# A change to a kernel

A Trainium2 kernel in raw Bass. Each change is traced through the code before it is run; then its result is given, and at the end why.

## The inputs

From the reference program:

~~~python
D_MODEL = 1024
BATCH = 1
SEQ = 256
DEPTH = 2
MLA_HEADS = 6
MLA_Q_RANK = 384
MLA_KV_RANK = 256
MLA_NOPE = 64
MLA_ROPE = 32
MLA_QK = MLA_NOPE + MLA_ROPE
MLA_V = 64
DIFF_HEADS = 4
DIFF_QK = 64
DIFF_V = 2 * DIFF_QK
GQA_HEADS = 6
GQA_KV_HEADS = 2
GQA_GROUP = GQA_HEADS // GQA_KV_HEADS
GQA_DIM = 64
GRID_W = 64
Q_BLOCK = 128
ROPE_THETA = 10000.0
EPS = 1e-6
FFN_HIDDEN = -(-(8 * D_MODEL) // (3 * 256)) * 256
IN_SIZES = [
    MLA_Q_RANK, MLA_KV_RANK, MLA_ROPE,
    DIFF_HEADS * 2 * DIFF_QK, DIFF_HEADS * 2 * DIFF_QK, DIFF_HEADS * DIFF_V,
    GQA_HEADS * GQA_DIM, GQA_KV_HEADS * GQA_DIM, GQA_KV_HEADS * GQA_DIM,
]
IN_WIDTH = sum(IN_SIZES)
IN_OFFSETS = [int(v) for v in np.cumsum(IN_SIZES)[:-1]]
MIX_WIDTH = MLA_HEADS * MLA_V + DIFF_HEADS * DIFF_V + GQA_HEADS * GQA_DIM
HEAD_DIM = 64
NA_HEADS = 8
NA_WIDTH = NA_HEADS * HEAD_DIM
NA_KH_MAX = 8
NA_KW = 16
NA_QCOLS = 16
NA_KCOLS = NA_QCOLS + NA_KW
SW_HEADS = 8
SW_KV_HEADS = 2
SW_WINDOW = 128
def setup_inputs(seed=0):
    out = dict(first_inputs(seed))
    for name, value in second_inputs(seed + 1).items():
        if name != "x":
            out[name + "_2"] = value
    return out
def setup_inputs(seed=0):
    import zlib
    import numpy as np
    out = dict(_drawn_inputs(seed))
    spreads = {}
    factors = {'mla_q_norm': 8.0,
     'mla_kv_norm': 8.0,
     'mla_q_gain': 8.0,
     'mla_k_gain': 8.0,
     'diff_q_gain': 4.109,
     'diff_k_gain': 3.832,
     'diff_out_gain': 4.325,
     'gqa_q_gain': 8.0,
     'gqa_k_gain': 8.0,
     'ffn_norm': 3.022,
     'emb_ln_g_2': 7.748,
     'emb_ln_b_2': 7.743,
     'b_gate_2': 34.288,
     'na_rpb_2': 8.0,
     'sw_sink_2': 64.0}
    for name, (base, spread) in spreads.items():
        noise = np.random.default_rng([zlib.crc32(name.encode()), seed]).standard_normal(out[name].shape)
        drawn = base * np.exp(spread * noise) if base else spread * noise
        out[name] = __import__('jax').numpy.asarray(drawn.astype(out[name].dtype))
    for name, factor in factors.items():
        out[name] = (out[name] * factor).astype(out[name].dtype)
    return out
~~~

## The kernel

This version passes the check below. Parts that the changes do not touch are left out, as marked.

~~~python
import math
from contextlib import ExitStack
import numpy as np
import concourse.bass as bass
from concourse import mybir
F32 = mybir.dt.float32
F32R = mybir.dt.float32r
I32 = mybir.dt.int32
U32 = mybir.dt.uint32
ALU = mybir.AluOpType
ACT = mybir.ActivationFunctionType
AX = mybir.AxisListType
P = 128
S = 256
TB = S // P
D = 1024
KD = D // P
LAYERS = 2
EPS = 1e-6
SMALL = 864
XW = 12
LN_EPS = 1e-5
ALPHA = (2 * LAYERS) ** 0.25
MH, MQR, MKVR, MNOPE, MROPE, MV = 6, 384, 256, 64, 32, 64
MQK = MNOPE + MROPE
DH, DQ = 4, 64
DV = 2 * DQ
GH, GKV, GD = 6, 2, 64
C_CQ, C_CKV = 0, MQR
C_KR = C_CKV + MKVR
C_DQ = C_KR + MROPE
C_DK = C_DQ + 2 * DH * DQ
C_GQ = C_DK + 2 * DH * DQ
C_GK = C_GQ + GH * GD
C_GV = C_GK + GKV * GD
C_DV = C_GV + GKV * GD
W_IN1 = C_DV + DH * DV
MIX = MH * MV + DH * DV + GH * GD
O_ORDER = [3, 4, 5, 6, 0, 1, 2, 7, 8, 9]
FF1 = 2816
HD = 64
NH, SH, SKV = 8, 8, 2
W_NA = NH * HD
W_QKV2 = 3 * W_NA + SH * HD + 2 * SKV * HD
C_QS = 3 * W_NA
C_KS = C_QS + SH * HD
C_VS = C_KS + SKV * HD
ROT = HD // 4
# ... lines 49 to 60 left out
def chunks_in1():
    return [(C_CQ, MQR), (C_CKV, MKVR + MROPE), (C_DQ, 2 * DH * DQ), (C_DK, 2 * DH * DQ), (C_DV, DH * DV),
# ... lines 63 to 80 left out
TOTAL = MOE_AT + NE * H_EXP
assert 2 * H_EXP % PERIOD == 0 and MOE_AT % 2 == 0 and TOTAL % 2 == 0
SOURCES = LAYERS * (4 + 8) + 4
LEAD = AHEAD
def mixer2_at(l):
    return LAYERS * H_L1 + l * (H_MIX2 + H_FF1)
def stream_order():
    order = list(range(TOTAL))
    late = sum(halves_of(w) for _, w in chunks_in1()[4:])
    for l in range(LAYERS):
        a = l * H_L1 + H_IN1 - late
        b = l * H_L1 + H_IN1 + H_UQ + H_UKV
        n = H_UQ + H_UKV
        order[a:b] = list(range(b - H_UKV, b)) + list(range(b - n, b - H_UKV)) + list(range(a, b - n))
        order[b:b + H_O] = [b + k for k in O_ORDER]
    for l in range(LAYERS):
        a = mixer2_at(l)
        order[a:a + 12] = list(range(a + 8, a + 12)) + list(range(a, a + 8))
    for x in range(1, NE):
        a = MOE_AT + x * H_EXP
        order[a - 2:a + 4] = [a, a + 1, a + 2, a + 3, a - 2, a - 1]
    return order
A_H = 0
A_QA = A_H + TB * W_IN1
A_KV = A_QA + TB * MH * MQK
# ... lines 106 to 112 stand in the diff
B_H = 0
B_G = B_H + TB * W_H2
B_SS = B_G + TB * 2 * D
JUNK = TB * W_QKV2
N_QK2 = NH + SH // 2 + SKV
assert N_QK2 <= N_QK
N_MAP1 = 2 * DH + GH + MH
N_MAP2 = NH + SH
B_BT = B_SS + 2 * TB * S
NBT = 5
N_RS = 84
B_T = B_BT + NBT * TB * S
assert JUNK + TB * D <= B_SS
E_SIL = 0
E_HH = E_SIL + TB * FC
E_S = E_HH + TB * FC
E_XT = JUNK + TB * D
ROPEW = 2 * (MQK + DQ + GD)
F_MQ, F_MK, F_DQ, F_DK, F_GQ, F_GK = 0, MQK, 2 * MQK, 2 * MQK + DQ, 2 * MQK + 2 * DQ, 2 * MQK + 2 * DQ + GD
R_G, R_GS, R_OG, R_LAM = 0, ROPEW, 2 * ROPEW, 2 * ROPEW + DV
ROWV = R_LAM + 4 * DQ
CG_ATTN, CG_FFN, CG_Q, CG_KV = 0, KD, 2 * KD, 2 * KD + MQR // P
CGW = CG_KV + MKVR // P
def pool_halves():
    own = set()
# ... lines 138 to 160 left out
def wait(e, sem, value):
    if not isinstance(value, int) or value > 0:
        e.wait_ge(sem, value)
class Stream:
    def __init__(self):
        self.s, self.periods = 0, 0
    def half(self, d=0):
        s = self.s + d
        return s, self.periods
    def done(self, d=0):
        return self.periods * PERIOD + (self.s + d + 1)
def build(nc, A):
    ctx = ExitStack()
    with ctx:
        def sb(name, shape, dt=F32):
            return ctx.enter_context(nc.sbuf_tensor(name, shape, dt))
        def sem(name):
            return ctx.enter_context(nc.semaphore(name))
        raw = sb("raw", [P, RAW, HALF])
        w_hi = sb("w_hi", [P, SPLIT, HALF], F32R)
        w_lo = sb("w_lo", [P, SPLIT, HALF], F32R)
        X = sb("X", [P, TB, D])
        KX = MIX // P
        x_hi = sb("x_hi", [P, KX, S], F32R)
        x_lo = sb("x_lo", [P, KX, S], F32R)
        O = sb("O", [P, TB, MIX])
        arena_at = nc.sbuf_base
        arena = sb("arena", [P, max(A_END, B_T)])
        halves_at = nc.alloc_sbuf_tensor_at("tokens", [P, 2, TB, D], F32R, offset=arena_at + 4 * E_XT)
# ... lines 190 to 196 stand in the diff
        ident = sb("ident", [P, P])
        colg = sb("colg", [P, LAYERS, CGW])
        bcol = sb("bcol", [P, N_GATE])
        rw = sb("rw", [P, KD, 2 * NE], F32R)
        flag = sb("flag", [P, 8], I32)
        idx = sb("idx", [P, TB, 8], U32)
        bank = [ctx.enter_context(nc.psum_tensor(f"bank{i}", [P, 512], F32)) for i in range(8)]
        XS = O[:, :, 0:D]
        H = arena[:, A_H:A_QA].rearrange("p (t n) -> p t n", t=TB)
        QA = arena[:, A_QA:A_KV].rearrange("p (t n) -> p t n", t=TB)
        KV = arena[:, A_KV:A_KA].rearrange("p (t n) -> p t n", t=TB)
        KA = arena[:, A_KA:A_MLA].rearrange("p (t n) -> p t n", t=TB)
        H2 = arena[:, B_H:B_G].rearrange("p (t n) -> p t n", t=TB)
        GT = arena[:, B_G:B_SS].rearrange("p (b n) -> p b n", n=S)
        SS = arena[:, B_SS:B_BT].rearrange("p (b t n) -> p b t n", b=2, t=TB)
        BT = arena[:, B_BT:B_T].rearrange("p (b t n) -> p b t n", b=NBT, t=TB)
        OT_hi, OT_lo = qk_t[:, 0:2 * N_NA, :], qk_l[:, 0:2 * N_NA, :]
        junk = arena[:, JUNK:JUNK + TB * D].rearrange("p (t n) -> p t n", t=TB)
        SIL = arena[:, E_SIL:E_HH].rearrange("p (t n) -> p t n", t=TB)
        HH = arena[:, E_HH:E_S].rearrange("p (t n) -> p t n", t=TB)
        SE = arena[:, E_S:E_S + TB * P].rearrange("p (t n) -> p t n", t=TB)
        YE_hi = qk_t[:, 0:D // S, :].rearrange("p b n -> p (b n)")
        YE_lo = qk_t[:, D // S:2 * D // S, :].rearrange("p b n -> p (b n)")
        SET = qk_t[:, 2 * D // S:2 * D // S + 4, :]
        XT = [halves_at[:, i, :, :] for i in range(2)]
        SE2 = picks_at[:, :, :]
        x_sets = [(x_hi, x_lo), (qk_l[:, 0:KD, :], qk_l[:, KD:2 * KD, :])]
        sum_bank = [bank[1], bank[3], bank[6], bank[7]]
        CT = tab[:, 0:TB * ROPEW].rearrange("p (t n) -> p t n", t=TB)
# ... lines 226 to 236 stand in the diff
            at[0] += n
            assert at[0] <= SMALL
            return small[:, at[0] - n:at[0]]
        half_c = sm(64)
        ms, rs = sm(N_RS), sm(N_RS)
        ssx, ssk = sm(2), sm(2)
        mx, negm, psum_, rsum, esink = sm(8), sm(8), sm(8), sm(8), sm(8)
        lamv, lame, nlam = sm(2), sm(2), sm(1)
        sinkb, nsinkb = sm(8), sm(8)
        zero, nrs = sm(1), sm(N_RS)
        sx, negmu, msx, rsx = sm(4), sm(2), sm(2), sm(2)
        rotc, rots = sm(TB * ROT), sm(TB * ROT)
        lg, m8, ixf = sm(16), sm(16), sm(16)
        dv, ev, w0, w1 = sm(2), sm(2), sm(2), sm(2)
        CW, POS = sm(2 * XW), sm(2 * XW)
        MSK = sm(16)
        oh0, oh1, tmp8 = sm(16), sm(16), sm(16)
        cntm = sm(8)
        cw_in, cw_slot, cw_pair = sm(4), sm(4), sm(4)
        og_col = sm(1)
        eps_c = sm(1)
        kr1, kr2 = sm(TB * MROPE), sm(TB * MROPE)
        iota8 = sm(8)
        iota = sb("iota", [P, S])
        tri, ones = tab[:, 2 * D:2 * D + P], tab[:, 2 * D + P:2 * D + 2 * P]
        router = sb("router", [P, KD, NE])
        raw_in = [sem(f"raw_in{i}") for i in range(RAW)]
        hi_done = sem("hi_done")
        lo_done = sem("lo_done")
        lo_pool = sem("lo_pool")
        w_used = sem("w_used")
        c_in = sem("c_in")
        x_in, first_in = sem("x_in"), sem("first_in")
        tab_in = sem("tab_in")
# ... lines 271 to 277 left out
        dve_step = sem("dve_step")
# ... lines 279 to 296 left out
        s_full = sem("s_full")
        mx_done = sem("mx_done")
        p_ready = sem("p_ready")
        pt_full = sem("pt_full")
# ... lines 301 to 341 left out
        def split_hi(e, st, d):
# ... lines 343 to 345 left out
            wait(e, w_used, st.done(d) - SPLIT)
# ... lines 347 to 398 left out
        def tp_stage(E, src, blocks, k0, gain=None, parts=1, banks=(4, 5, 6, 7), between=None):
            e = E.e
            E.pairs = (blocks + 1) // 2
            for b0 in range(0, blocks, 2):
# ... lines 403 to 406 left out
                if E.kind == "pe":
                    wait(e, tp_lo, E.tp.at(1 - len(banks)))
                    for b in range(nb):
                        for tb in range(TB):
                            i = e.transpose(pb[:, b * S + tb * P:b * S + (tb + 1) * P],
                                            src[:, tb, (b0 + b) * P:(b0 + b + 1) * P], ident[:, :])
# ... lines 413 to 446 left out
        def need_rs(E, n=None):
# ... lines 448 to 453 left out
        def row_scale(E, eps):
            if E.kind == "pool":
                e = E.e
                e.wait_ge(sq_done, E.xr.at(1))
                e.tensor_scalar(msx, ssx, 1.0 / D, eps, ALU.mult, ALU.add).then_inc(msx_done, 1)
# ... lines 459 to 463 left out
        def norm_transposes(E, gain, banks, first=False):
# ... lines 465 to 467 left out
        def gemm_cols(E, width, evac_act, evac_dve, fresh=False, aside=None, kn=KD, b=None):
# ... lines 469 to 474 left out
            if E.kind == "pe":
                wait(e, acc_act, E.acc.at(1 - 2))
                wait(e, acc_dve, E.acc.at(1 - 2))
# ... lines 478 to 500 left out
        def gemm_rows(E, nh, k0, b0=0):
# ... lines 502 to 513 left out
        def scalar_rows(E, fn, b0=0):
# ... lines 515 to 521 left out
        def over_heads(tab4, n):
            return tab4.unsqueeze(2).to_broadcast([P, TB, n, tab4.shape[2]])
        def scales(at, n, d):
            return rs[:, at:at + TB * n].rearrange("p (t h) -> p t h", t=TB).unsqueeze(3).to_broadcast([P, TB, n, d])
# ... lines 526 to 534 left out
        def sums(E, at, n, d, y):
            E.link(E.e.tensor_reduce(ms[:, at:at + TB * n], y.rearrange("p (m d) -> p m d", d=d), AX.X, ALU.add))
        def mean(E, at, n, d, whole):
            a, b = (1.0, EPS * d) if whole else (1.0 / d, EPS)
            return E.e.tensor_scalar(ms[:, at:at + n], ms[:, at:at + n], a, b, ALU.mult, ALU.add)
# ... lines 540 to 552 left out
        def unit(E, bk, dst, srcs, w=P, scale=1.0, gains=None, lag=1):
# ... lines 554 to 558 left out
            if E.kind == "pe":
                wait(e, qk_lo, E.qk.at(1 - lag))
                for b, src in enumerate(srcs):
                    for tb in range(TB):
                        i = e.transpose(pb[:, b * S + tb * P:b * S + (tb + 1) * P], src(tb), ident[:, :])
# ... lines 564 to 583 left out
                E.b2 = E.qk.at()
        def attention(E, maps, aside, act_copies=False, units=None, lag=1):
            e = E.e
            M = len(maps)
            O_BANK = bank[3]
            def by_act(m):
                return act_copies or m % 2 == 0
            def copied(m):
                n = sum(by_act(j) == by_act(m) for j in range(m + 1))
                return (pt_act, E.pa.at(n)) if by_act(m) else (pt_dve, E.pd.at(n))
            def copy(m):
                g = E.map.at(m)
                e.wait_ge(pt_full, g + 1)
                wait(e, o_full, g + 1 - 2)
                src = bank[2][:, :].rearrange("p (k n) -> p k n", k=TB)
                if E.kind == "act":
                    nc.scalar.copy(PT[:, m % 2, :, :], src).then_inc(pt_act, 1)
                else:
                    e.tensor_copy(PT[:, m % 2, :, :], src).then_inc(pt_dve, 1)
            values = E.acc.at()
            for step in range(M + lag + 1):
                m = step - lag
                if 0 <= m < M and E.kind == "act" and by_act(m):
                    copy(m)
                m = step
                if m < M:
                    a = maps[m]
                    g = E.map.at(m)
                    sc2 = slice(2 * (m % 4), 2 * (m % 4) + 2)
                    pair = a.get("pair")
                    if E.kind == "pe" and pair != 1:
                        two = maps[m:m + 2] if pair == 0 else [a]
                        for x in two:
                            e.wait_ge(qk_lo, x["ready"]())
                        if m == 0:
                            wait(e, acc_dve, values)
                        wait(e, mx_done, g if pair == 0 else g - 1)
                        for tb in range(TB):
                            t = slice(tb * P, (tb + 1) * P)
                            for part in range(3):
                                for n, x in enumerate(two):
                                    (qb, q0, q1), (kb, k0, k1) = x["q"], x["k"]
                                    q = (qk_l if part == 2 else qk_t)[q0:q1, qb, t]
                                    k = (qk_l if part == 1 else qk_t)[k0:k1, kb, :]
                                    i = e.matmul(bank[(m + n) % 2][:, tb * S:(tb + 1) * S], q, k,
# ... lines 629 to 651 stand in the diff
                m = step - lag
                if 0 <= m < M:
                    g = E.map.at(m)
                    tbk = bank[2]
                    if E.kind == "pe":
                        e.wait_ge(p_ready, g + 1)
                        if m:
                            e.wait_ge(*copied(m - 1))
                        wait(e, qk_lo, E.b2)
# ... lines 661 to 667 stand in the diff
                m = step - lag - 1
                if 0 <= m < M:
                    a = maps[m]
                    g = E.map.at(m)
                    w = a["width"]
                    ob = O_BANK
                    sc2 = slice(2 * (m % 4), 2 * (m % 4) + 2)
                    if E.kind == "pe":
                        if m == 0:
                            wait(e, acc_act, values)
                            wait(e, acc_dve, values)
                        e.wait_ge(*copied(m))
                        wait(e, o_done, g)
                        for tb in range(TB):
                            for kb in range(TB):
                                i = e.matmul(ob[:, tb * w:(tb + 1) * w], PT[:, m % 2, kb, tb * P:(tb + 1) * P],
                                             a["v"](kb), start=kb == 0, stop=kb == TB - 1)
                        i.then_inc(o_full, 1)
                    if E.kind == "dve":
                        e.wait_ge(p_ready, g + 1)
                        E.link(e.reciprocal(rsum[:, sc2], psum_[:, sc2]))
                        if a.get("minus"):
                            E.link(e.tensor_scalar(rsum[:, sc2], rsum[:, sc2], nlam[:, 0:1], None, ALU.mult))
                        e.wait_ge(o_full, g + 1)
                        src = ob[:, 0:TB * w].rearrange("p (t n) -> p t n", t=TB)
                        r = rsum[:, sc2].unsqueeze(2).to_broadcast([P, TB, w])
                        if a.get("minus"):
                            for tb in range(TB):
                                j = 2 * (m % 4) + tb
                                i = e.scalar_tensor_tensor(a["out"][:, tb], src[:, tb], rsum[:, j:j + 1],
                                                           a["out"][:, tb], ALU.mult, ALU.add)
                        else:
                            i = e.tensor_tensor(a["out"], src, r, ALU.mult)
                        i.then_inc(o_done, 1)
                if units and not units(step, True):
                    units(step)
                aside(step)
                if units and units(step, True):
                    if E.kind == "pe" and step < M + lag:
                        e.wait_ge(*copied(step - lag))
                    units(step)
            E.pa.n += sum(by_act(m) for m in range(M))
            E.pd.n += sum(not by_act(m) for m in range(M))
            E.map.n += M
        def paired_attention(E, maps, aside, pairs_before):
            e = E.e
            M = len(maps)
            def copied(m):
                return (pt_act, E.pa.at(m // 2 + 1)) if m % 2 == 0 else (pt_dve, E.pd.at(m // 2 + 1))
            def copy(m):
                e.wait_ge(pt_full, E.map.at(m) + 1)
                wait(e, ot_full, pairs_before + m // 2)
                src = bank[2][:, :].rearrange("p (k n) -> p k n", k=TB)
                if E.kind == "act":
                    nc.scalar.copy(PT[:, m % 2, :, :], src).then_inc(pt_act, 1)
                else:
                    e.tensor_copy(PT[:, m % 2, :, :], src).then_inc(pt_dve, 1)
            def scores(two, m):
                for i, a in enumerate(two):
                    e.wait_ge(a.get("made", qk_lo), a["ready"]())
                wait(e, mx_done, E.map.at(m))
                for tb in range(TB):
                    t = slice(tb * P, (tb + 1) * P)
                    for step in range(3):
                        for i, a in enumerate(two):
                            (qb, q0, q1), (kb, k0, k1) = a["q"], a["k"]
                            q = (qk_l if step == 2 else qk_t)[q0:q1, qb, t]
                            k = (qk_l if step == 1 else qk_t)[k0:k1, kb, :]
                            x = e.matmul(bank[i][:, tb * S:(tb + 1) * S], q, k, start=step == 0, stop=step == 2)
                            if tb == TB - 1 and step == 2:
                                x.then_inc(s_full, 1)
            for step in range(M + 2):
# ... lines 740 to 742 left out
                if m < M:
                    a = maps[m]
                    g = E.map.at(m)
                    sc2 = slice(2 * (m % 4), 2 * (m % 4) + 2)
                    if E.kind == "pe" and m % 2 == 0:
                        scores(maps[m:m + 2], m)
                    if E.kind == "dve":
                        e.wait_ge(s_full, g + 1)
                        a["bias_wait"](E)
                        wait(e, p_ready, g + 1 - 2)
                        for tb in range(TB):
                            i = e.tensor_tensor_reduce(SS[:, m % 2, tb, :], bank[m % 2][:, tb * S:(tb + 1) * S],
                                                       a["bias"][:, tb, :], -1.0, a.get("nsink", 3.0e38),
                                                       ALU.add, ALU.min,
                                                       negm[:, 2 * (m % 4) + tb:2 * (m % 4) + tb + 1])
                        i.then_inc(mx_done, 1)
                    if E.kind == "act":
                        e.wait_ge(mx_done, g + 1)
                        wait(e, pt_full, g + 1 - 2)
                        if "sink" in a:
                            nc.scalar.activation(esink[:, sc2], negm[:, sc2], ACT.Exp, bias=a["sink"], scale=1.0)
                        for tb in range(TB):
                            j = 2 * (m % 4) + tb
                            i = nc.scalar.activation(PP[:, m % 2, tb, :], SS[:, m % 2, tb, :], ACT.Exp,
                                                     bias=negm[:, j:j + 1], scale=-1.0,
                                                     accum_out=psum_[:, j:j + 1])
                        i.then_inc(p_ready, 1)
                    if E.kind == "dve":
# ... lines 771 to 773 left out
                        if "sink" in a:
                            E.link(e.tensor_tensor(psum_[:, sc2], psum_[:, sc2], esink[:, sc2], ALU.add))
                        E.link(e.reciprocal(rsum[:, sc2], psum_[:, sc2]))
                        for tb in range(TB):
                            j = 2 * (m % 4) + tb
                            i = e.tensor_scalar(PP[:, m % 2, tb, :], PP[:, m % 2, tb, :], rsum[:, j:j + 1], None,
# ... lines 780 to 782 left out
                if 0 <= m < M:
                    if E.kind == "pe":
# ... lines 785 to 787 left out
                        for kb in range(TB):
                            for tb in range(TB):
                                i = e.transpose(bank[2][:, kb * S + tb * P:kb * S + (tb + 1) * P],
                                                PP[:, m % 2, tb, kb * P:(kb + 1) * P], ident[:, :])
                        i.then_inc(pt_full, 1)
                    if E.kind == "dve" and m == M - 1:
                        copy(m)
                if step >= 3 and step % 2 == 1:
# ... lines 796 to 798 left out
                    if E.kind == "pe":
                        e.wait_ge(*copied(2 * p))
                        e.wait_ge(*copied(2 * p + 1))
                        wait(e, ot_lo, n - 2)
                        for kb in range(TB):
                            for c in range(2):
                                i = e.matmul(bank[3][c * HD:(c + 1) * HD, half], maps[2 * p + c]["v"](kb),
                                             PT[:, c, kb, :], start=kb == 0, stop=kb == TB - 1)
# ... lines 807 to 818 left out
        def add_to_x(E, alpha, banks):
            e = E.e
            if E.kind == "dve":
                for c in range(2):
                    for tb in range(TB):
                        x = X[:, tb, c * 512:(c + 1) * 512]
                        i = e.scalar_tensor_tensor(x, x, alpha, banks[2 * tb + c][:, :], ALU.mult, ALU.add)
# ... lines 826 to 831 left out
        def first_layer(E, l):
# ... lines 833 to 855 left out
            def rotate(part, c, f, at):
# ... lines 857 to 868 left out
                if part == 1 and c == C_DQ:
                    rows_made["diff"] = E.rs.at()
                    if E.kind == "dve":
                        E.link(crossed(E, x, 8, f, [(0, DQ)], z, 0))
                        E.link(e.tensor_tensor(x, x, over_heads(CT[:, :, f:f + DQ], 8), ALU.mult))
                        e.tensor_tensor(x, x, z, ALU.add).then_inc(qk_src, 1)
                    E.qks.n += 1
                if part == 1 and c == C_DK and E.kind == "dve":
                    E.link(turned(E, x, 8, f, [(0, DQ)], heads_view(t1, 8, 64), z, 0))
                    E.link(e.tensor_tensor(t1, t1, t2, ALU.add))
# ... lines 879 to 883 left out
            def latent_squares(part):
                if part == 0:
# ... lines 886 to 889 left out
                    if E.kind == "act":
                        e.wait_ge(hs_src, E.hs.at())
                        for j, (c, n) in enumerate(((C_CQ, MQR), (C_CKV, MKVR))):
# ... lines 893 to 898 left out
                if part == 1:
                    if E.kind == "dve":
                        e.wait_ge(hs_done, E.hs.at())
                        e.tensor_scalar(ms[:, at_l:at_l + 4], ms[:, at_l:at_l + 4], 1.0, EPS, ALU.mult,
                                        ALU.add).then_inc(ms_ready, 1)
# ... lines 904 to 922 left out
            def gain_column():
                if E.kind == "pe":
                    e.wait_ge(tab_in, (l + 1) * 48)
                    e.wait_ge(qk_lo, E.qk.at())
                    e.transpose(bank[0][:, 0:P], rowv[:, R_OG:R_OG + DV], ident[:, :]).then_inc(og_full, 1)
# ... lines 928 to 941 left out
            def latent_rows(kn, n, b0, tiles, dst, j, aside):
                if E.kind == "act":
                    need_rs(E, rows_made["latent"])
                if E.kind == "pe":
                    e.wait_ge(qk_lo, E.qk.at())
                    if b0 == 4:
                        wait(e, acc_act, E.acc.at(-1))
                        wait(e, acc_dve, E.acc.at(-1))
# ... lines 950 to 997 left out
            def tables(part):
                if E.kind == "dve" and part == 0:
                    e.wait_ge(tab_in, (l + 1) * 48)
                if E.kind == "dve" and part < 2:
                    ta, g = ((CT, R_G), (ST, R_GS))[part]
                    e.tensor_tensor(ta, ta, rowv[:, g:g + ROPEW].unsqueeze(1).to_broadcast([P, TB, ROPEW]), ALU.mult)
                if E.kind == "dve" and part == 2:
                    for j in range(2):
                        a = R_LAM + 2 * j * DQ
                        i = e.tensor_tensor_reduce(t1[:, 0:DQ], rowv[:, a:a + DQ], rowv[:, a + DQ:a + 2 * DQ], 1.0, 0.0,
                                                   ALU.mult, ALU.add, lamv[:, j:j + 1])
                        E.link(i)
                    e.engine_nop().then_inc(lam_sum, 1)
                if E.kind == "act" and part == 2:
                    e.wait_ge(lam_sum, l + 1)
                    nc.scalar.activation(lame[:, :], lamv[:, :], ACT.Exp).then_inc(lam_exp, 1)
                if E.kind == "dve" and part == 3:
                    e.wait_ge(lam_exp, l + 1)
                    E.link(e.tensor_tensor(nlam[:, :], lame[:, 1:2], lame[:, 0:1], ALU.subtract))
                    E.link(e.tensor_scalar(nlam[:, :], nlam[:, :], -lambda_init, None, ALU.add))
# ... lines 1018 to 1037 left out
            def latent_heads(step):
# ... lines 1039 to 1046 left out
                ksq = arena[:, A_KA:A_KA + TB * MH * MNOPE]
# ... lines 1048 to 1050 left out
                if step == 1:
                    if E.kind == "dve":
# ... lines 1053 to 1055 left out
                        for tb in range(TB):
                            E.link(e.tensor_tensor_reduce(z[:, 0:MROPE], kr[:, tb, 0], kr[:, tb, 0], 1.0, 0.0,
                                                          ALU.mult, ALU.add, ssk[:, tb:tb + 1]))
                        m = ms[:, at_mk:at_mk + nq_].rearrange("p (t h) -> p t h", t=TB)
                        E.link(e.tensor_tensor(m, m, ssk.unsqueeze(2).to_broadcast([P, TB, MH]), ALU.add))
# ... lines 1061 to 1065 left out
                if step == 2 and E.kind == "dve":
# ... lines 1067 to 1069 left out
                    E.link(e.tensor_tensor(q4[:, :, :, MNOPE:MQK], q4[:, :, :, MNOPE:MQK], zq, ALU.add))
                if step == 3 and E.kind == "dve":
# ... lines 1072 to 1076 left out
                    E.link(e.tensor_tensor(kr1, kr1, kr2, ALU.add))
                if step == 4 and E.kind == "dve":
                    need_rs(E, rows_made["mla"])
                    e.tensor_tensor(k4[:, :, :, 0:MNOPE], heads_view(yk, MH, MNOPE), scales(at_mk, MH, MNOPE), ALU.mult)
                    kb = kr1.rearrange("p (t h d) -> p t h d", t=TB, h=1)
                    for tb in range(TB):
                        r = rs[:, at_mk + tb * MH:at_mk + (tb + 1) * MH].unsqueeze(2).to_broadcast([P, MH, MROPE])
                        i = e.tensor_tensor(k4[:, tb, :, MNOPE:MQK], kb[:, tb].to_broadcast([P, MH, MROPE]), r,
# ... lines 1085 to 1089 left out
            def grouped(part, c, h, f, at):
# ... lines 1091 to 1103 left out
                if part == 1 and c == C_GQ:
                    rows_made["gqa"] = E.rs.at()
                    if E.kind == "dve":
                        E.link(crossed(E, x, h, f, turns, z, 0))
                        E.link(e.tensor_tensor(x, x, over_heads(CT[:, :, f:f + GD], h), ALU.mult))
                        e.tensor_tensor(x, x, z, ALU.add).then_inc(qk_src, 1)
                        drain_dve(E)
                    E.qks.n += 1
                if part == 1 and c == C_GK and E.kind == "dve":
                    E.link(turned(E, x, h, f, turns, heads_view(y, h, GD), z, 0))
                    E.link(e.tensor_tensor(heads_view(y, h, GD), heads_view(y, h, GD), z, ALU.add))
# ... lines 1115 to 1120 left out
            def diff_norm(h0, part):
                n = DH // 2
                at = at_d + h0 * TB
                a = MH * MV + h0 * DV
                x3 = O[:, :, a:a + n * DV]
                x = x3.rearrange("p t (h d) -> p t h d", h=n)
                y = sc_mla[:, 0:TB * n * DV]
# ... lines 1128 to 1130 left out
                if part == 1:
                    if E.kind == "dve":
                        e.wait_ge(hs_done, E.hs.at())
                        sums(E, at, n, DV, y)
                        mean(E, at, TB * n, DV, False).then_inc(ms_ready, 1)
                    rsqrt(E, at, TB * n)
                if part == 2:
                    if E.kind == "dve":
                        need_rs(E)
                        e.tensor_tensor(x, x, scales(at, n, DV), ALU.mult).then_inc(qk_src, 1)
# ... lines 1141 to 1212 left out
                    unit(E, 4 + step % 2, pair_of(b_gq + j), [blk(H, C_GQ + (j + i) * P) for i in range(2)], lag=2)
                    ready[MH] = E.qk.at()
                if step == 13:
                    if E.kind == "pe":
                        e.wait_ge(qk_src, made["diff23"])
                    out_unit(7, 5, 2, 2 * DH, scale=og_col[:, 0:1], lag=2)
                if step == 15:
                    out_unit(2, 0, 2, 2 * DH + 4)
                if step == 17:
                    out_unit(2, 2, 1, 2 * DH + 6)
                if step == 19:
                    out_unit(2, 7, 1, 2 * DH + 9)
                if step == 21:
                    out_unit(2, 8, 1, 2 * DH + 11)
            gq, gkv = column_halves(5, 4), column_halves(6, 6)
            def fill(step):
                if step in (0, 2, 4, 6, 7):
                    if step == 0 and E.kind == "pe":
                        wait(e, acc_act, E.acc.at())
                        wait(e, acc_dve, E.acc.at())
                    next(gq, None)
                if step in (8, 9, 10):
                    if step == 8 and E.kind == "pe":
                        e.wait_ge(qk_lo, ready[1])
# ... lines 1237 to 1244 stand in the diff
                        grouped(0, C_GQ, GH, F_GQ, at_g)
                    else:
                        diff_norm(0, step - 6)
                if step == 9:
                    grouped(1, C_GQ, GH, F_GQ, at_g)
                    made["gq"] = E.qks.at()
                    diff_norm(0, 2)
                    made["diff01"] = E.qks.at()
                if step in (10, 11):
                    diff_norm(DH // 2, step - 10)
                if step == 11:
                    grouped(0, C_GK, GKV, F_GK, at_g + TB * GH)
                if step == 12:
                    diff_norm(DH // 2, 2)
                    made["diff23"] = E.qks.at()
                    grouped(1, C_GK, GKV, F_GK, at_g + TB * GH)
                    grouped(2, C_GK, GKV, F_GK, at_g + TB * GH)
                    made["gk"] = E.qks.at()
            def rows(at, n):
                return nrs[:, at:at + n + 1:n]
            def first(h, at, n):
                return dict(norms=slice(at, at + n)) if h == 0 else {}
            maps = []
            for h in range(DH):
                for c in range(2):
                    o = MH * MV + h * DV
                    maps.append(dict(pair=c, **first(2 * h + c, at_q, 2 * TB * DH),
                                     q=(h, c * 64, c * 64 + 64), k=(DH + h, c * 64, c * 64 + 64),
                                     rows=rows(at_q + 2 * h + c, 2 * DH), rows_made=lambda: rows_made["diff"],
                                     width=DV, minus=c == 1, ready=lambda h=h: diff_ready[h // 2],
                                     v=lambda kb, h=h: H[:, kb, C_DV + h * DV:C_DV + (h + 1) * DV],
                                     out=O[:, :, o:o + DV]))
            for h in range(MH):
                maps.append(dict(**first(h, at_m, TB * MH), q=(place(2 * h), 0, MQK), k=(place(2 * h + 1), 0, MQK), rows=rows(at_m + h, MH), rows_made=lambda: rows_made["mla"], width=MV,
                                 ready=lambda h=h: ready[h],
                                 v=lambda kb, h=h: KV[:, kb, h * P + MNOPE:(h + 1) * P],
                                 out=O[:, :, h * MV:(h + 1) * MV]))
            for i in range(GH):
                kv = i % GKV
                h = kv * gg + i // GKV
                maps.append(dict(pair=kv, **first(i, at_g, TB * GH), q=(b_gq + h % gg, kv * 64, kv * 64 + 64), k=(b_gq + gg, kv * 64, kv * 64 + 64),
                                 rows=rows(at_g + 2 * (h % gg) + kv, GH), rows_made=lambda: rows_made["gqa"],
                                 width=GD, ready=lambda: ready[MH],
                                 v=lambda kb, kv=kv: H[:, kb, C_GV + kv * GD:C_GV + (kv + 1) * GD],
                                 out=O[:, :, MH * MV + DH * DV + h * GD:MH * MV + DH * DV + (h + 1) * GD]))
            attention(E, maps, fill, act_copies=True, units=units, lag=2)
# ... lines 1291 to 1307 left out
        def ffn(E, nc_, tbs, t0=0, hook=None, scaled=False, chain=0, enter=None):
# ... lines 1309 to 1319 left out
            def gu_half(hx, fresh=False, t0=t0, b0=0, free=False, xs=(x_hi, x_lo)):
# ... lines 1321 to 1329 left out
                if E.kind == "pe" and hx == 0 and not free:
                    wait(e, h_ready, E.ff.at())
# ... lines 1332 to 1334 left out
            def turn(step=None, hook=hook, hT=(hT_hi, hT_lo)):
# ... lines 1336 to 1342 left out
                if E.kind == "pe":
                    e.wait_ge(h_ready, n)
                    for f in range(2):
                        for tb in range(tbs):
                            i = e.transpose(tr[f][:, tb * P:(tb + 1) * P], HH[:, tb, f * P:(f + 1) * P], ident[:, :])
# ... lines 1348 to 1532 left out
        def ln_add(E, tb, alpha, banks, landed=None):
            e = E.e
            if E.kind == "dve":
                for c in range(2):
# ... lines 1537 to 1539 left out
                    i = e.scalar_tensor_tensor(x, x, alpha, banks[2 * tb + c][:, :], ALU.mult, ALU.add,
                                               accum_out=sx[:, 2 * tb + c:2 * tb + c + 1])
                E.link(i)
                E.link(e.tensor_tensor(negmu[:, tb:tb + 1], sx[:, 2 * tb:2 * tb + 1], sx[:, 2 * tb + 1:2 * tb + 2],
                                       ALU.add))
# ... lines 1545 to 1560 left out
        def ln_mid(E, tb):
            e = E.e
            if E.kind == "dve":
                e.wait_ge(lnb_in, E.ln.at(1) * 16)
                e.wait_ge(mu_ready, TB * E.ln.at() + tb + 1)
                E.link(e.scalar_tensor_tensor(XS[:, tb, :], X[:, tb, :], negmu[:, tb:tb + 1], GB[:, 0:D],
                                              ALU.add, ALU.mult))
        def ln_last(E, tb):
            e = E.e
            if E.kind == "dve":
                e.wait_ge(ln_rs, TB * E.ln.at() + tb + 1)
                for c in range(2):
                    w = slice(c * 512, (c + 1) * 512)
                    e.scalar_tensor_tensor(X[:, tb, w], XS[:, tb, w], rsx[:, tb:tb + 1],
                                           GB[:, D + c * 512:D + (c + 1) * 512], ALU.mult, ALU.add).then_inc(
                                               tp_src, 1)
        def tb_blocks(E, tb, banks):
            e = E.e
            t = slice(tb * P, (tb + 1) * P)
            for u in range(2):
# ... lines 1581 to 1583 left out
                if E.kind == "pe":
                    e.wait_ge(tp_src, E.src.at(2 * tb + u + 1))
                    for b in range(4):
                        k = 4 * u + b
                        i = e.transpose(pb[:, b * P:(b + 1) * P], X[:, tb, k * P:(k + 1) * P], ident[:, :])
# ... lines 1589 to 1596 left out
        def crossing(E, alpha, tail, part, routed=False):
# ... lines 1598 to 1661 left out
        def second_mixer(E, l, enter):
# ... lines 1663 to 1759 left out
            def bias_columns():
                if E.kind == "pe":
                    e.wait_ge(gb_in, (l + 1) * 16)
                    e.transpose(bank[4][:, 0:N_GATE], GT[0:N_GATE, N_GATE - 3, 0:P],
                                ident[0:N_GATE, 0:N_GATE]).then_inc(bc_full, 1)
# ... lines 1765 to 1767 left out
            def rotary():
                if E.kind == "dve":
# ... lines 1770 to 1773 left out
                    for tb in range(TB):
                        x = H2[:, tb, a:a + n * HD].rearrange("p (h d) -> p h d", h=n)[:, :, 0:ROT]
                        c = rotc[:, tb * ROT:(tb + 1) * ROT].unsqueeze(1).to_broadcast([P, n, ROT])
# ... lines 1777 to 1780 left out
                        for i0, i1 in ((0, h), (h, 0)):
                            i = e.tensor_tensor(z[:, :, i0:i0 + h], x[:, :, i1:i1 + h],
                                                rots[:, tb * ROT + i0:tb * ROT + i0 + h].unsqueeze(1).to_broadcast(
                                                    [P, n, h]), ALU.mult)
                        E.link(i)
                        E.link(e.tensor_tensor(x, y, z, ALU.add))
                    k0 = W_NA + SH * HD
                    for tb in range(TB):
                        x = H2[:, tb, k0:k0 + SKV * HD].rearrange("p (k d) -> p k d", k=SKV).unsqueeze(2)
                        i = e.tensor_copy(GT[:, KS2 + tb, :].rearrange("p (k c d) -> p k c d", k=SKV, c=2),
                                          x.to_broadcast([P, SKV, 2, HD]))
# ... lines 1792 to 1831 left out
            def gated(j):
# ... lines 1833 to 1835 left out
                if E.kind == "dve":
# ... lines 1837 to 1842 left out
                    e.tensor_tensor(z, z, g, ALU.add).then_inc(yg_src, 1)
# ... lines 1844 to 1880 left out
            def next_half():
# ... lines 1882 to 1886 left out
                if E.kind == "pe":
                    e.wait_ge(bc_done, l + 1)
                    wait(e, acc_act, E.acc.at())
                    wait(e, acc_dve, E.acc.at())
# ... lines 1891 to 1895 left out
                for c in range(4):
                    if E.kind == "pe":
                        e.wait_ge(qk_lo, E.qk.at())
                        wait(e, gate_raw, n_gate + 4 * c - 4)
# ... lines 1900 to 1922 left out
            maps = []
            for h in range(NH):
# ... lines 1925 to 1928 left out
                maps.append(dict(q=(j, p0, p0 + 64), k=(N_NA + j, p0, p0 + 64),
                                 bias=BT[:, h % (NBT - 1)], bias_wait=bias_wait,
                                 v=lambda kb, h=h: H2[:, kb, h * HD:(h + 1) * HD],
                                 made=proj_lo, ready=lambda: n_proj + N_NA))
            for h in range(SH):
                kv, c = h // sg, h % 2 * HD
                maps.append(dict(q=(NH + h // 2, c, c + HD), k=(NH + SH // 2 + kv, c, c + HD),
                                 bias=BT[:, NBT - 1], bias_wait=lambda E: None,
                                 sink=sinkb[:, h:h + 1], nsink=nsinkb[:, h:h + 1],
                                 v=lambda kb, kv=kv: H2[:, kb, W_H2 - P + kv * HD:W_H2 - P + (kv + 1) * HD],
# ... lines 1939 to 1942 left out
            paired_attention(E, maps, fill, n_pair)
# ... lines 1944 to 1983 left out
        def moe(E, enter):
# ... lines 1985 to 1991 left out
            if E.kind == "dve":
                e.wait_ge(lg_full, 1)
                E.link(e.tensor_reduce(lg.rearrange("p (t n) -> p t n", t=TB), bank[0][:, 0:4 * NE].rearrange(
                    "p (t a n) -> p t n a", t=TB, a=2), AX.X, ALU.add))
# ... lines 1996 to 2004 left out
                io = iota8.unsqueeze(1).to_broadcast([P, TB, 8])
                v3 = lambda a: a.rearrange("p (t n) -> p t n", t=TB)
                e.tensor_tensor(v3(oh0), io, x3[:, :, 0:1].to_broadcast([P, TB, 8]), ALU.is_equal)
                e.tensor_tensor(v3(oh1), io, x3[:, :, 1:2].to_broadcast([P, TB, 8]), ALU.is_equal)
                e.tensor_tensor(dv.unsqueeze(2), m3[:, :, 1:2], m3[:, :, 0:1], ALU.subtract).then_inc(top_done, 1)
                e.wait_ge(exp_done, 1)
                E.link(e.tensor_scalar(w1, ev, 1.0, None, ALU.add))
# ... lines 2012 to 2016 left out
                e.tensor_tensor(cw3, v3(oh0), w0.unsqueeze(2).to_broadcast([P, TB, 8]), ALU.mult)
                E.link(e.tensor_tensor(v3(tmp8), v3(oh1), w1.unsqueeze(2).to_broadcast([P, TB, 8]), ALU.mult))
                E.link(e.tensor_tensor(cw3, cw3, v3(tmp8), ALU.add))
                e.tensor_tensor(MSK, oh0, oh1, ALU.add).then_inc(route, 1)
            if E.kind == "act":
                e.wait_ge(top_done, 1)
                nc.scalar.activation(ev, dv, ACT.Exp).then_inc(exp_done, 1)
# ... lines 2024 to 2031 left out
            if E.kind == "dve":
                e.wait_ge(pos_full, 1)
                E.link(e.tensor_scalar(ps3, bank[2][:, 0:16].rearrange("p (t n) -> p t n", t=TB), 1.0, None, ALU.add))
                E.link(e.tensor_tensor(ps3, ps3, v3(MSK), ALU.mult))
                E.link(e.tensor_scalar(ps3, ps3, -1.0, None, ALU.add))
# ... lines 2037 to 2079 left out
        def pair_piece(E, p, q):
# ... lines 2081 to 2096 left out
            if j < 2:
                if E.kind == "pe":
                    for tb in range(TB):
                        i = e.transpose(out[:, tb * P:(tb + 1) * P], SE2[:, tb, j * P:(j + 1) * P].bitcast(F32),
                                        ident[:, :])
# ... lines 2102 to 2114 left out
        def gather_piece(E, p, buf, out=bank[2][:, 2 * P:4 * P], si=None):
# ... lines 2116 to 2119 left out
            if E.kind == "pe":
# ... lines 2121 to 2125 left out
                for j in range(2):
# ... lines 2127 to 2132 left out
                    else:
                        i = e.transpose(o, SE[:, j, :], ident[:, :])
# ... lines 2135 to 2144 left out
        def scatter(E, buf, first=False, last=False):
# ... lines 2146 to 2228 left out
        def program(E):
# ... lines 2230 to 2232 left out
            if E.kind == "dve":
# ... lines 2234 to 2236 left out
                e.memset(zero, 0.0)
# ... lines 2238 to 2261 left out
        def pool_tables(E, l):
            if E.kind == "pool":
# ... lines 2264 to 2266 left out
                e.dma_start(rowv, A["rowv"][l:l + 1, :].to_broadcast([P, ROWV])).then_inc(tab_in, 16)
        def pool_ln(E, n):
            if E.kind == "pool":
# ... lines 2270 to 2275 left out
                e.dma_start(GB, A["lngb"][n:n + 1, :].to_broadcast([P, 2 * D])).then_inc(lnb_in, 16)
        def pool_mixer(E, l):
# ... lines 2278 to 2284 left out
            e.dma_start(sinkb, A["sink"][l:l + 1, :].to_broadcast([P, SH])).then_inc(bg_in, 16)
# ... lines 2286 to 2289 left out
        def pool_bias(E, l, step):
            h = step + NBT - 2
            if E.kind == "pool" and NBT - 1 <= h < NH:
                E.e.wait_ge(mx_done, E.map.at(step))
# ... lines 2294 to 2300 left out
        def _(sp):
            sp.dma_start(X[:, :, :], A["x"].rearrange("(t p) n -> p t n", p=P)).then_inc(x_in, 16)
            sp.dma_start(ident[:, :], A["ident"]).then_inc(first_in, 16)
# ... lines 2304 to 2394 left out
def _layout(a):
# ... lines 2396 to 2398 left out
    for l in range(LAYERS):
        w = f("w_in")[l]
        v = C_GQ
        w = np.concatenate([w[:, :v], w[:, v + DH * DV:], w[:, v:v + DH * DV]], 1)
# ... lines 2403 to 2432 left out
    one, zero = np.ones((S, MNOPE), np.float32), np.zeros((S, MNOPE), np.float32)
    mc, msn = [one, cm, cm], [zero, -snm, snm]
# ... lines 2435 to 2455 left out
    out["ident"] = np.eye(P, dtype=np.float32)
# ... lines 2457 to 2472 left out
~~~

## The check

Each version is built for the chip and then run in the instruction-level simulator with its race detector on. The run must end, and the outputs must be finite and agree with the reference within bounds. A version can fail by a data race, a semaphore race, a deadlock, NaN or inf, wrong values, a read of memory that it has not written, or a refusal by the build. The simulator fills memory that was never written with NaN and refuses most reads of bytes that still belong to an earlier tile.

## Change 1, to the kernel above

~~~diff
--- before.py
+++ after.py
@@ -106,7 +106,7 @@
 A_KA = A_KV + TB * MH * (MNOPE + MV)
 A_MLA = A_KA + TB * MH * MQK
 A_T3 = A_MLA + TB * MH * (MQK + MROPE)
-A_END = A_T3 + TB * DV
+A_END = A_T3
 N_QK1 = 2 * DH + GH // GKV + 1
 N_QK = N_QK1 + 2 * MH - 2 * DH
 W_H2 = W_QKV2 - 2 * W_NA
@@ -190,7 +190,7 @@
         picks_at = nc.alloc_sbuf_tensor_at("picks", [P, TB, 2 * P], F32R, offset=arena_at + 4 * (E_S + TB * P))
         qk_t = sb("qk_t", [P, N_QK, S], F32R)
         qk_l = sb("qk_l", [P, N_QK, S], F32R)
-        PP = sb("PP", [P, 2, TB, S])
+        PP = sb("PP", [P, 4, TB, S])
         PT = sb("PT", [P, 2, TB, S])
         tab = sb("tab", [P, 2 * TB * ROPEW + ROWV])
         small = sb("small", [P, SMALL])
@@ -226,11 +226,10 @@
         ST = tab[:, TB * ROPEW:2 * TB * ROPEW].rearrange("p (t n) -> p t n", t=TB)
         rowv = tab[:, 2 * TB * ROPEW:]
         GB = tab[:, 0:2 * D]
-        BG = PP[:, :, :, :].rearrange("p b t n -> p (b t n)")
+        BG = PP[:, 0:2, :, :].rearrange("p b t n -> p (b t n)")
         BG2 = PT[:, :, :, :].rearrange("p b t n -> p (b t n)")
         t1, t2 = BG, BG2
         sc_mla = arena[:, A_MLA:A_T3]
-        t3 = arena[:, A_T3:A_END]
         hT_hi, hT_lo = x_hi[:, KD:KD + 2, :], x_lo[:, KD:KD + 2, :]
         at = [0]
         def sm(n):
@@ -629,23 +628,25 @@
                                                  start=part == 0, stop=part == 2)
                                     if tb == TB - 1 and part == 2:
                                         i.then_inc(s_full, 1)
-                    if E.kind == "dve":
+                    if E.kind == "dve" and pair != 1:
                         if "norms" in a:
                             need_rs(E, a["rows_made"]())
                             E.link(e.tensor_scalar(nrs[:, a["norms"]], rs[:, a["norms"]], -1.0, None, ALU.mult))
-                        e.wait_ge(s_full, g + 1)
-                        wait(e, pt_full, g + 1 - 2)
-                        for tb in range(TB):
-                            j = 2 * (m % 4) + tb
-                            i = e.tensor_tensor_reduce(PP[:, m % 2, tb, :], bank[m % 2][:, tb * S:(tb + 1) * S],
-                                                       zero.to_broadcast([P, S]), a["rows"][:, tb:tb + 1], 3.0e38,
-                                                       ALU.add, ALU.min, negm[:, j:j + 1])
-                        i.then_inc(mx_done, 1)
+                        for n, x in enumerate(maps[m:m + 2] if pair == 0 else [a]):
+                            e.wait_ge(s_full, g + n + 1)
+                            wait(e, pt_full, g + n + 1 - 4)
+                            for tb in range(TB):
+                                j = 2 * ((m + n) % 4) + tb
+                                i = e.tensor_tensor_reduce(PP[:, (m + n) % 4, tb, :],
+                                                           bank[(m + n) % 2][:, tb * S:(tb + 1) * S],
+                                                           zero.to_broadcast([P, S]), x["rows"][:, tb:tb + 1], 3.0e38,
+                                                           ALU.add, ALU.min, negm[:, j:j + 1])
+                            i.then_inc(mx_done, 1)
                     if E.kind == "act":
                         e.wait_ge(mx_done, g + 1)
                         for tb in range(TB):
                             j = 2 * (m % 4) + tb
-                            i = nc.scalar.activation(PP[:, m % 2, tb, :], PP[:, m % 2, tb, :], ACT.Exp,
+                            i = nc.scalar.activation(PP[:, m % 4, tb, :], PP[:, m % 4, tb, :], ACT.Exp,
                                                      bias=negm[:, j:j + 1], scale=-1.0,
                                                      accum_out=psum_[:, j:j + 1])
                         i.then_inc(p_ready, 1)
@@ -661,7 +662,7 @@
                         for kb in range(TB):
                             for tb in range(TB):
                                 i = e.transpose(tbk[:, kb * S + tb * P:kb * S + (tb + 1) * P],
-                                                PP[:, m % 2, tb, kb * P:(kb + 1) * P], ident[:, :])
+                                                PP[:, m % 4, tb, kb * P:(kb + 1) * P], ident[:, :])
                         i.then_inc(pt_full, 1)
                     if E.kind == "dve" and not by_act(m):
                         copy(m)
@@ -1237,8 +1238,10 @@
                     next(gkv, None)
                 if step >= 14:
                     out_half(step - 14)
-                if step < 5:
-                    latent_heads(step)
+                if step == 0:
+                    latent_heads(0)
+                if 2 <= step < 6:
+                    latent_heads(step - 1)
                     made["mla"] = E.qks.at()
                 if step in (6, 7, 8):
                     if step == 8:
~~~

### Trace

1. Hunks in order.
   - Layout: `A_END = A_T3`, so the arena loses TB*DV = 256 floats.
   - `PP` goes from 2 to 4 slots.
   - `BG` (hence `t1`) becomes `PP[:, 0:2]`, and `t3` is deleted.
   - In `attention`, DVE handles both maps of a pair at the even step. Its PP slot becomes `(m + n) % 4`, and its wait on `pt_full` becomes `g + n + 1 - 4`. It touches banks 0 and 1, `s_full`, `mx_done` and `negm`.
   - ACT's exponential and PE's transposes use `PP[:, m % 4]`.
   - `fill` runs `latent_heads(0)` at step 0 and parts 1 to 4 at steps 2 to 5, formerly 1 to 4.

2. Arena size. W_IN1 = 2848, so A_QA = 5696, A_KV = 6848, A_KA = 8384, A_MLA = 9536 and A_T3 = 11072. Does anything placed inside overrun? B_T = 6656 + 1024 + 2560 = 10240. `tokens` starts at E_XT = 4608 + 2048 = 6656 and takes 4096, ending at 10752. Both end below 11072. Net SBUF growth is 4096 - 1024 = 3072 bytes. RAW, HALF and SPLIT are left out, so no total can be formed. Other uses of `t3`, if any, are not printed.

3. `BG` still has 2*2*256 = 1024 floats, the old size, and `t1` keeps its first 1024 floats of PP. `paired_attention` uses slots 0 and 1 through `m % 2`. Slots 2 and 3 have no printed user except `attention`, and each is written by `tensor_tensor_reduce` before ACT reads it.

4. Map list: 8 differential maps in pairs (0,1)...(6,7), 6 single maps 8 to 13, then 6 grouped maps in pairs (14,15)...(18,19). M = 20, lag = 2, and `act_copies=True`, so ACT does every PT copy.

5. Can the pair loop starve? At step 4 PE issues scores for maps 4 and 5 after `mx_done` >= 4, and increments `s_full` to 5 and 6. DVE waits for 5 and then 6, with `pt_full` >= 1 and >= 2. Those transposes are of maps 0 and 1, issued by PE at steps 2 and 3. At step 14, `pt_full` >= 11 and 12 means maps 10 and 11, issued at steps 12 and 13. At step 18, 15 and 16 mean maps 14 and 15, issued at steps 16 and 17. None depends on the DVE work now waiting, so no cycle appears here.

6. PP and score banks. Slot `(m + n) % 4` was last read by the transposes of map m + n - 4, and `pt_full` >= m + n - 3 is exactly their completion. Bank reuse is held by `wait(e, mx_done, g if pair == 0 else g - 1)`. The `negm` slot of map m + n - 4 was read by its exponential, which precedes `p_ready` and then those transposes. `nrs` is filled under `"norms" in a`, present on maps 0, 8 and 14, none of them a skipped second map.

7. `psum_` also has four slots. ACT writes `accum_out=psum_[:, j:j + 1]` for map m. DVE reads the slot for map m - 4 in `E.link(e.reciprocal(rsum[:, sc2], psum_[:, sc2]))`, in the output stage at step (m - 4) + lag + 1 = m - 1. Formerly DVE made `mx_done` of map m at step m, after that read in its own sequence with its link. ACT's `e.wait_ge(mx_done, g + 1)` therefore carried the read order.

8. For an odd map of a pair, `mx_done` now comes at step m - 1, and the output stage stands later in that step. Take m = 17. At step 16 DVE reduces maps 16 and 17, brings `mx_done` to 18, and only then reaches the output stage of map 13. It reads `psum_[:, 2:4]`, since 13 % 4 = 1. ACT's exponential of map 17 writes `psum_[:, 2:4]`, since 17 % 4 = 1. Its `mx_done` wait can now pass before the reciprocal. The engines have separate instruction streams joined only through semaphores, as the Trainium skill's "Trainium Architecture — The Big Picture" states.

9. Does another wait of ACT restore that order? Before exponential 17, ACT does `copy(15)` at step 17. It waits `pt_full` >= 16 and `o_full` >= 14. The latter is PE's product for map 13. That product waits on `copied(13)` and `wait(e, o_done, g)`, which is 13, so only DVE's output of map 12 is covered. DVE's reciprocal of map 13 comes after that and needs nothing from this product; `o_full` is waited on only after it.

10. Does `pt_full` >= 16 help? PE's transposes of map 15 wait for `p_ready` >= 16, `copied(14)` and `qk_lo` at `E.b2`. The bank-2 unit printed before it is at step 15, `out_unit(2, 0, ...)`, and the next is at step 17. Printed code gives the step-17 transposes before the end-of-step `units` call, so the older unit covers DVE only up to step 15. PE's wait for `o_done` >= 14 is in step 17's output stage, after these transposes. The path therefore does not contain the map-13 reciprocal.

11. Other incidental order. At step 16 the aside is `out_half(2)`, whose body is not printed. The column helper's printed waits, `acc_act` and `acc_dve` at `E.acc.at(1 - 2)`, concern earlier evacuations. At step 6, `diff_norm(0, 0)` may make ACT await DVE through `hs_src`, which could cover m = 7. That does not cover m = 17. m = 5 against map 1, m = 15 against map 11 and m = 19 against map 15 have the same inversion. The first of these has a step-4 aside whose printed part 3 is DVE-only.

12. Is this only a distant possibility in time? At step 16 the reciprocal starts soon after the second reduction, while ACT may be waiting for the same `mx_done`. A fast DVE normally reads early and keeps values right. A detector that asks for a semaphore path still finds ACT's write unordered with DVE's read.

13. `latent_heads`. Part 4 writes the `k4` keys at step 5 instead of 4, and `made["mla"]` is renewed after each part from step 2. MLA scores first run at map 8 and wait `qk_lo` through `ready[h]`. The units for those heads are left out, so whether one at step 5 takes an old `made["mla"]` cannot be settled.

14. The firmest finding is the reuse of `psum_` slots: the early `mx_done` no longer follows the reciprocal of four maps before. Values would most likely survive by timing, and no deadlock was found. The unseen unit code and SBUF total rank below. The forecast is an unordered ACT write against a DVE read in `psum_`, reported as a data race.

Verdict before the run: it fails with a data race (chance of passing: 23 in 100).

### Result

The version failed with a data race.

~~~text
RaceCondition: Single-core race (core 0)
WRITE(small) without proper synchronization with prior op READ(small) which is DVE instruction #129, but this WRITE is only synchronized with DVE instructions through #128.
Prior Instruction I-23887 : DVE Reciprocal wait:S[p_ready]>=2 out=[dt.float32@small_set+262:[[864, 128], [1, 2]]] in=[dt.float32@small_set+254:[[864, 128], [1, 2]]]  update:S[dve_step]++1
Current Instruction I-17927 : ACT Activation wait:S[mx_done]>=6 out=[dt.float32@PP_set+512:[[2048, 128], [1, 256]], dt.float32@small_set+254:[[864, 128], [1, 1]]] in=[dt.float32@PP_set+512:[[2048, 128], [1, 256]], dt.float32@small_set+246:[[864, 128], [1, 1]], -1, 0] func=ActivationFunctionType.Exp 
~~~

## Trying a fix

Steps 7 and 8 found this; step 11 lists this pair. `p_ready` >= 2 marks DVE's reciprocal of map 1, `mx_done` >= 6 ACT's exponential of map 5, and offset 254 is their shared `psum_[:, 2:3]`. ACT must await map m - 4's `o_done`, which follows that reciprocal.

~~~diff
--- before.py
+++ after.py
@@ -645,4 +645,5 @@
                     if E.kind == "act":
                         e.wait_ge(mx_done, g + 1)
+                        wait(e, o_done, g + 1 - 4)
                         for tb in range(TB):
                             j = 2 * (m % 4) + tb
~~~

For map 5 the new wait asks `o_done` >= 2, an increment DVE makes after map 1's reciprocal. Maps 15, 17 and 19 are covered likewise. Map m - 4's output comes at step m - 1 and needs nothing from exponential m, so no cycle is expected. No space is added. The moved `latent_heads` parts and left-out units or asides that relied on the late `mx_done` may still hide a second race. Chance of passing: 77 in 100.

The patched version passed the check.

The run confirms that the fault is gone in the simulator and that no second fault was hidden; the patched version was not run on a chip. The patch is a cure: early reductions, four `PP` slots and the `latent_heads` shift stay. For the second map of a pair it gives up overlap of exponential m with output m - 4, and waits for that whole output where the reciprocal alone would do. A wait on the reciprocal's own `dve_step` increment is narrower, but its count is not printed.

## Why change 1 failed

The deciding rule is the message's: a write must be synchronized with the earlier read. The Trainium skill's architecture page calls unsynced concurrent access a real hazard. Before the change, DVE's program order protected `psum_`, with the reciprocal ahead of the signal. ACT does one more exponential and a `copy` first, which may give DVE time to read; whether a run on the chip would lose the sums was not tested.

The trace in hindsight. The forecast was right. Steps 7 and 8 decided it, and step 11 listed the reported pair.

Step 10 for map 17 and step 11's remarks on asides rest partly on left-out unit and helper bodies, and the message confirms only maps 5 and 1. Step 12's "normally reads early" is a guess.

The patched version keeps the four `PP` slots and the `latent_heads` shift and passes. Step 2's doubt about space and step 13's doubt about an old `made["mla"]` are therefore settled for the build and the simulator.

To carry over. When a producer's signal is moved earlier, check every rotating buffer that the signal also guarded for reuse. Enlarging `PP` did not cover `psum_`, whose reader stood after the moved signal in the same engine's order.
